# A change to a kernel

A Trainium2 kernel in Tile. Each change is traced through the code before it is run; then its result is given, and at the end why.

## The inputs

From the reference program:

~~~python
D_MODEL = 2048
BATCH = 1
SEQ = 256
DEPTH = 1
DEC_BATCH = 8
DEC_SEQ = 4
PAST_LEN = 2048
PAGE_SIZE = 128
D_MIX = 2 * D_MODEL
D_SSD = D_MIX // 2
SSD_HEAD_DIM = 64
SSD_HEADS = D_SSD // SSD_HEAD_DIM
SSD_GROUPS = 4
SSD_STATE = 128
SSD_CHUNK = 128
CONV_W = 4
CONV_DIM = D_SSD + 2 * SSD_GROUPS * SSD_STATE
D_CM = D_MIX - D_SSD
CM_GROUPS = 16
CM_GROUP_DIM = D_CM // CM_GROUPS
CM_CHUNK = 128
D_FF = -(-(8 * D_MODEL) // (3 * 256)) * 256
D_PLE = 256
D_IN = 2 * D_SSD + 2 * SSD_GROUPS * SSD_STATE + SSD_HEADS + 2 * D_CM
EPS = 1e-6
kernel_name = "hybrid_ssd_chunkmlp_decoder_step"
_first_inputs = setup_inputs
~~~

The reference program's inputs, by name, type and shape:

~~~text
x_prompt: float32 [1, 256, 2048]
x_sample: float32 [8, 4, 2048]
state_ssm: float32 [1, 8, 32, 64, 128]
state_conv: float32 [1, 8, 3, 3072]
p_prompt: float32 [1, 1, 256, 256]
p_sample: float32 [1, 8, 4, 256]
g_mix: float32 [1, 2048]
w_in: float32 [1, 2048, 9248]
conv_w: float32 [1, 4, 3072]
conv_b: float32 [1, 3072]
dt_bias: float32 [1, 32]
a_log: float32 [1, 32]
d_skip: float32 [1, 32]
g_ssd: float32 [1, 2048]
g_cm: float32 [1, 2048]
w_s: float32 [1, 16, 128, 128]
b_s: float32 [1, 16, 128]
w_out: float32 [1, 4096, 2048]
g_ffn: float32 [1, 2048]
w_gate: float32 [1, 2048, 5632]
w_up: float32 [1, 2048, 5632]
w_down: float32 [1, 5632, 2048]
g_pg: float32 [1, 2048]
w_pg: float32 [1, 2048, 2048]
w_ple: float32 [1, 256, 2048]
g_final: float32 [2048]
~~~

## The kernel

This version passes the check below.

~~~python
import math
from contextlib import ExitStack
import numpy as np
import concourse.bass as bass
import concourse.tile as tile
from concourse import mybir
from concourse._compat import with_exitstack
F32 = mybir.dt.float32
F32R = mybir.dt.float32r
I32 = mybir.dt.int32
AF = mybir.ActivationFunctionType
ALU = mybir.AluOpType
PSUM = bass.MemoryType.PSUM
P = 128
NT = 288
KD = 16
EPS = 1e-6
NSLAB = 72
GELU_A = math.sqrt(0.044715)
GELU_B = math.sqrt(2.0 / math.pi)
V_MIX, V_FFN, V_PG, V_FIN, V_SSD, V_CM, V_DSK, V_CB, V_CW = 0, 16, 32, 48, 64, 80, 96, 112, 136
NVEC = 232
C_T1, C_U, C_I, C_I4, C_RM, C_TS, C_US, C_BM = 0, 128, 256, 384, 416, 424, 552, 680
NCST = 936
@with_exitstack
def hybrid_step(ctx: ExitStack, tc: tile.TileContext, xT, wa, wd, wple, pT, vec, cst, wdt, dtal,
                sconv, h0T, wsT, wsS, bsP, bsS,
                o_y, o_ssmp, o_conv, o_ssms, o_v):
    nc = tc.nc
    cp = ctx.enter_context(tc.tile_pool(name="const", bufs=1))
    st = ctx.enter_context(tc.tile_pool(name="stream", bufs=3))
    sp = ctx.enter_context(tc.tile_pool(name="slabs", bufs=NSLAB))
    box = dict(pool=sp, tag="slab", bufs=NSLAB)
    pa = ctx.enter_context(tc.tile_pool(name="pacc", bufs=3, space=PSUM))
    pb = ctx.enter_context(tc.tile_pool(name="pbig", bufs=5, space=PSUM))
    def slab(dt=F32, name="slab"):
        return sp.tile([P, NT], dt, tag="slab", name=name)
    def tmp(name):
        return box["pool"].tile([P, NT], F32, tag=box["tag"], name=name, bufs=box["bufs"])
    def big(name="pb"):
        return pb.tile([P, 512], F32, tag="pb", name=name)
    def small(shape, name, bufs=1, dt=F32):
        return cp.tile(shape, dt, tag=name, name=name, bufs=bufs)
    def r3(ap, b):
        return ap.rearrange("p (a b) -> p a b", b=b)
    def bc_in(ap, n):
        return ap.unsqueeze(2).to_broadcast([ap.shape[0], ap.shape[1], n])
    def bc_mid(ap, n):
        return ap.unsqueeze(1).to_broadcast([ap.shape[0], n, ap.shape[1]])
    def f32(ap):
        return ap.bitcast(F32)
    def rsqrt_compact(ss, n, eps, name):
        x = small([P, 3], name + "x")
        y = small([P, 3], name + "y")
        t = small([P, 3], name + "t")
        nc.vector.tensor_scalar(x, ss, 1.0 / n, eps, op0=ALU.mult, op1=ALU.add)
        nc.vector.tensor_scalar(t.bitcast(I32), x.bitcast(I32), 1, None, op0=ALU.logical_shift_right)
        nc.vector.tensor_scalar(y.bitcast(I32), t.bitcast(I32), -1, 0x5F3759DF, op0=ALU.mult, op1=ALU.add)
        for _ in range(3):
            nc.vector.tensor_mul(t, y, y)
            nc.vector.scalar_tensor_tensor(t, t, -0.5, x, op0=ALU.mult, op1=ALU.mult)
            nc.vector.scalar_tensor_tensor(y, t, 1.5, y, op0=ALU.add, op1=ALU.mult)
        return y
    def rep4(pool, ap, eng=None):
        r = pool.tile([P, P], F32, tag="rep4", name="rep4", bufs=2 if pool is cp else 5)
        (eng or nc.gpsimd).tensor_copy(r3(r, 32), bc_mid(ap, 4))
        return r
    def rstd_compact(acc, n, eps, name):
        accs = acc if isinstance(acc, list) else [acc]
        ps = big()
        for c in range(3):
            for i, a in enumerate(accs):
                lhs = a[:, c * P:(c + 1) * P] if c < 2 else rep4(cp, a[:, 256:288], nc.vector)
                nc.tensor.matmul(ps[:, c:c + 1], lhsT=lhs, rhs=ones[:, 0:1], start=i == 0, stop=i == len(accs) - 1)
        return rsqrt_compact(ps[:, 0:3], n, eps, name)
    def bcast_tokens(r, keep_psum=False):
        ps = big()
        for c in range(2):
            nc.tensor.matmul(ps[:, c * P:(c + 1) * P], lhsT=r[:, c:c + 1].to_broadcast([P, P]),
                             rhs=ident, start=True, stop=True)
        nc.tensor.matmul(ps[:, 256:288], lhsT=r[0:32, 2:3].to_broadcast([32, P]),
                         rhs=ident[0:32, 0:32], start=True, stop=True)
        if keep_psum:
            return ps[:, :NT]
        o = slab(name="rs")
        nc.scalar.copy(o, ps[:, :NT])
        return o
    class SumSq:
        def __init__(self):
            self.acc = None
        def add(self, x, scratch=None):
            s = scratch if scratch is not None else tmp("sq") if self.acc is not None else slab(name="sq")
            nc.scalar.activation(s, x, AF.Square)
            if self.acc is None:
                self.acc = s
            else:
                nc.gpsimd.tensor_add(self.acc, self.acc, s)
    def split(x, gain=None, const=None, make=None):
        make = make or slab
        hi, lo = make(F32R, "hi"), make(F32R, "lo")
        if gain is not None:
            nc.scalar.activation(hi, x, AF.Identity, scale=gain)
            nc.vector.scalar_tensor_tensor(lo, x, gain, f32(hi), op0=ALU.mult, op1=ALU.subtract)
        elif const is not None:
            nc.scalar.activation(hi, x, AF.Copy, scale=const)
            nc.vector.scalar_tensor_tensor(lo, x, const, f32(hi), op0=ALU.mult, op1=ALU.subtract)
        else:
            nc.scalar.copy(hi, x)
            nc.vector.tensor_sub(lo, x, f32(hi))
        return hi, lo
    def load(src, k):
        raw = st.tile([P, 2048], F32, tag="raw", name="raw")
        nc.sync.dma_start(raw[:, :k * P], src.rearrange("p k m -> p (k m)"))
        return raw
    def split_w(raw, k0, n):
        w_hi = st.tile([P, 1024], F32R, tag="whi", name="whi")
        w_lo = st.tile([P, 1024], F32R, tag="wlo", name="wlo")
        a, b = w_hi[:, :n * P], w_lo[:, :n * P]
        r = raw[:, k0 * P:(k0 + n) * P]
        nc.scalar.copy(a, r)
        nc.vector.tensor_sub(b, r, f32(a))
        return w_hi, w_lo
    def mm3(ps, w, k, act, first, last):
        hi, lo = act
        wh, wl = w[0][:, k * P:(k + 1) * P], w[1][:, k * P:(k + 1) * P]
        nc.tensor.matmul(ps, lhsT=wh, rhs=hi, start=first, stop=False)
        nc.tensor.matmul(ps, lhsT=wh, rhs=lo, start=False, stop=False)
        nc.tensor.matmul(ps, lhsT=wl, rhs=hi, start=False, stop=last)
    def mtile(srcs, acts, loaded=None):
        ps = pa.tile([P, NT], F32, tag="acc", name="acc")
        total, at = len(acts), 0
        for src in srcs:
            k = src.shape[1]
            raw = loaded.pop(0) if loaded else load(src, k)
            for k0 in range(0, k, 8) if k > 11 else ((0, 6) if k > 8 else (0,)):
                n = min(8, k - k0) if k > 11 else ((6, k - 6)[k0 > 0] if k > 8 else k)
                w = split_w(raw, k0, n)
                for i in range(n):
                    mm3(ps, w, i, acts[at], at == 0, at == total - 1)
                    at += 1
        return ps
    vecs = small([P, NVEC], "vec")
    csts = small([P, NCST], "cst")
    dtals = small([P, 64], "dtal")
    scv = small([P, 24, 8, 3], "scv")
    cvo = small([P, 24, 9, 3], "cvo")
    ones = small([P, P], "ones")
    T1, U, ident = (csts[:, c:c + P] for c in (C_T1, C_U, C_I))
    I4 = csts[:, C_I4:C_I4 + 32]
    rmask = csts[:, C_RM:C_RM + 8]
    TsR, UsR = csts[0:32, C_TS:C_TS + P], csts[0:32, C_US:C_US + P]
    Ts, Us = TsR[:, 0:32], UsR[:, 0:32]
    bmask = csts[:, C_BM:C_BM + 256]
    def vcol(base, i):
        return vecs[:, base + i:base + i + 1]
    warm = small([P, 1], "warm")
    nc.gpsimd.memset(ones, 1.0)
    nc.scalar.activation(warm, ones[:, 0:1], AF.Exp)
    start = tc.tile_pool(name="start", bufs=1)
    s0 = start.__enter__()
    xin = [s0.tile([P, 4, NT], F32, name=f"xin{q}") for q in range(4)]
    wdts = s0.tile([P, KD, 32], F32, name="wdts")
    gw = s0.tile([P, KD, 32], F32, name="gw")
    cwh = small([P, 120], "cwh")
    wu = big("warm")
    for _ in range(14):
        nc.tensor.matmul(wu[:, 0:P], lhsT=ones, rhs=ones, start=True, stop=True)
    nc.scalar.dma_start(vecs, vec)
    first = []
    for q in range(4):
        nc.sync.dma_start(xin[q], xT[:, 4 * q:4 * q + 4])
        raw = st.tile([P, 2048], F32, tag="raw", name="raw")
        nc.sync.dma_start(raw[:, 0:1024].rearrange("p (m k) -> p m k", m=2),
                          wa[0:2, :, 4 * q:4 * q + 4].rearrange("m p k j -> p m (k j)"))
        first.append(raw)
        if q == 0:
            nc.sync.dma_start(wdts, wdt)
    w2 = load(wa[2], KD)
    nc.sync.dma_start(csts, cst)
    nc.sync.dma_start(dtals, dtal)
    nc.sync.dma_start(scv, sconv)
    xk = [xin[k // 4][:, k % 4] for k in range(KD)]
    n_act = []
    ps01 = [pa.tile([P, NT], F32, tag="acc", name="acc") for _ in range(2)]
    pdt = big("pdt")
    for q in range(4):
        n_act += [split(xk[k], gain=vcol(V_MIX, k)) for k in range(4 * q, 4 * q + 4)]
        w = split_w(first[q], 0, 8)
        for m in range(2):
            for k in range(4):
                mm3(ps01[m], w, 4 * m + k, n_act[4 * q + k], q == 0 and k == 0, q == 3 and k == 3)
        if q == 0:
            nc.vector.tensor_mul(gw, wdts, bc_in(vecs[:, V_MIX:V_MIX + 16], 32))
        for k in range(4):
            nc.tensor.matmul(pdt[32 * k:32 * k + 32, 0:NT], lhsT=gw[:, 4 * q + k], rhs=xk[4 * q + k],
                             start=q == 0, stop=q == 3, tile_position=(0, 32 * k))
    nc.vector.tensor_scalar_mul(cwh, vecs[:, V_CB:V_CB + 120], 0.5)
    def x_sumsq():
        sq = [s0.tile([P, 4, NT], F32, name=f"sq{q}") for q in range(4)]
        for q in range(4):
            nc.scalar.activation(sq[q], xin[q], AF.Square)
            if q % 2:
                nc.vector.tensor_add(sq[q - 1], sq[q - 1], sq[q])
        a = sq[0]
        nc.vector.tensor_add(a, a, sq[2])
        nc.vector.tensor_add(a[:, 0:2], a[:, 0:2], a[:, 2:4])
        nc.vector.tensor_add(a[:, 0], a[:, 0], a[:, 1])
        return a[:, 0]
    dt = small([P, 3, 32], "dt")
    dtA = small([P, 3, 32], "dtA")
    dtAh = small([P, 3, 32], "dtAh", dt=F32R)
    dtAl = small([P, 3, 32], "dtAl", dt=F32R)
    Ur = small([P, P], "Ur", dt=F32R)
    dec = small([P, 3, 32], "dec")
    Etm = small([P, 2, 32], "Etm")
    dec1 = small([P, 32], "dec1")
    decS = small([P, 8, 32], "decS")
    rs_box = {}
    def norm_work():
        rs_box["r"] = rstd_compact(x_sumsq(), 2048.0, EPS, "rm")
    def dt_work():
        df = s0.tile([P, 384], F32, name="dtf")
        nc.scalar.copy(df[:, 0:NT], pdt[:, 0:NT])
        nc.vector.tensor_copy(r3(df[:, NT:384], 32), bc_mid(df[:, 256:288], 3))
        pd = big("pd")
        for c in range(3):
            nc.tensor.matmul(pd[:, 32 * c:32 * c + 32], lhsT=df[:, c * P:(c + 1) * P], rhs=I4, start=True, stop=True)
        x, t, w, s = (small([P, 3, 32], "dtw" + n) for n in "xtws")
        for c in range(3):
            nc.vector.scalar_tensor_tensor(x[:, c], pd[:, 32 * c:32 * c + 32], rs_box["r"][:, c:c + 1],
                                           dtals[:, 0:32], op0=ALU.mult, op1=ALU.add)
        nc.vector.scalar_tensor_tensor(t, x, -1.0, x, op0=ALU.mult, op1=ALU.max)
        nc.scalar.activation(t, t, AF.Exp, scale=-1.0)
        nc.vector.tensor_scalar_add(w, t, 2.0)
        nc.vector.reciprocal(w, w)
        nc.vector.tensor_mul(w, w, t)
        nc.vector.tensor_mul(s, w, w)
        nc.vector.tensor_scalar_mul(t, s, 1.0 / 17.0)
        for j in (15, 13, 11, 9, 7, 5, 3):
            nc.vector.scalar_tensor_tensor(t, t, 1.0 / j, s, op0=ALU.add, op1=ALU.mult)
        nc.vector.scalar_tensor_tensor(t, t, 1.0, w, op0=ALU.add, op1=ALU.mult)
        nc.vector.tensor_scalar_max(x, x, 0.0)
        nc.vector.scalar_tensor_tensor(dt, t, 2.0, x, op0=ALU.mult, op1=ALU.add)
        ea = small([P, 32], "ea")
        nc.scalar.activation(ea, dtals[:, 32:64], AF.Exp)
        nc.vector.scalar_tensor_tensor(dtA, dt, -1.0, bc_mid(ea, 3), op0=ALU.mult, op1=ALU.mult)
        nc.vector.tensor_copy(dtAh, dtA)
        nc.vector.tensor_sub(dtAl, dtA, f32(dtAh))
        nc.scalar.copy(Ur, U)
    def decay_work():
        ps = big("pdec")
        nc.tensor.matmul(ps[:, 0:64], lhsT=U, rhs=dtA[:, 0:2], start=True, stop=True)
        nc.tensor.matmul(ps[:, 64:96], lhsT=UsR, rhs=dtA[0:32, 2], start=True, stop=True)
        nc.tensor.matmul(ps[:, 96:128], lhsT=T1, rhs=dtA[:, 1], start=True, stop=True)
        nc.tensor.matmul(ps[:, 128:160], lhsT=TsR, rhs=dtA[0:32, 2], start=True, stop=True)
        nc.tensor.matmul(ps[:, 160:192], lhsT=ones, rhs=dtA[:, 1], start=True, stop=True)
        nc.scalar.activation(dec.rearrange("p a b -> p (a b)"), ps[:, 0:96], AF.Exp)
        nc.scalar.activation(Etm.rearrange("p a b -> p (a b)"), ps[:, 96:160], AF.Exp)
        nc.scalar.activation(dec1, ps[:, 160:192], AF.Exp)
    def decay_sample():
        ps = big("pdec")
        for b in range(8):
            nc.tensor.matmul(ps[:, 192 + 32 * b:224 + 32 * b], lhsT=rmask[0:32, b:b + 1].to_broadcast([32, P]),
                             rhs=dtA[0:32, 2], start=True, stop=True)
        nc.scalar.activation(decS.rearrange("p a b -> p (a b)"), ps[:, 192:448], AF.Exp)
    sd_box = {}
    ssd_done = set()
    conv = {}
    def conv_tile(i, ps):
        rs = rs_box["rs"]
        cb = st.tile([P, 315], F32, tag="cbuf", name="cbuf", bufs=2)
        pr, sa = cb[:, 0:259], cb[:, 259:315].rearrange("p (b t) -> p b t", t=7)
        nc.gpsimd.memset(pr[:, 0:3], 0.0)
        nc.gpsimd.tensor_copy(sa[:, :, 0:3], scv[:, i])
        nc.vector.tensor_mul(pr[:, 3:259], ps[:, 0:256], rs[:, 0:256])
        nc.vector.tensor_mul(sa[:, :, 3:7], r3(ps[:, 256:288], 4), r3(rs[:, 256:288], 4))
        nc.gpsimd.tensor_copy(cvo[:, i, 0], pr[:, 256:259])
        nc.gpsimd.tensor_copy(cvo[:, i, 1:9], sa[:, :, 4:7])
        a, t = slab(name="cva"), slab(name="cvt")
        asm = r3(a[:, 256:288], 4)
        wt = [cwh[:, 24 + 4 * i + j:25 + 4 * i + j] for j in range(4)]
        nc.scalar.activation(a[:, 0:256], pr[:, 0:256], AF.Identity, scale=wt[0], bias=cwh[:, i:i + 1])
        nc.gpsimd.tensor_scalar(asm, sa[:, :, 0:4], wt[0], cwh[:, i:i + 1], op0=ALU.mult, op1=ALU.add)
        for j in range(1, 4):
            nc.vector.scalar_tensor_tensor(a[:, 0:256], pr[:, j:j + 256], wt[j], a[:, 0:256],
                                           op0=ALU.mult, op1=ALU.add)
            nc.vector.scalar_tensor_tensor(asm, sa[:, :, j:j + 4], wt[j], asm, op0=ALU.mult, op1=ALU.add)
        nc.scalar.activation(t, a, AF.Tanh)
        nc.vector.scalar_tensor_tensor(a, t, 1.0, a, op0=ALU.add, op1=ALU.mult)
        conv[i] = a
    def ssd_group(g):
        sd = sd_box["pool"]
        def T(shape, name, bufs=1, dtp=F32):
            return sd.tile(shape, dtp, tag=name, name=name, bufs=bufs)
        xs = [conv[4 * g + j] for j in range(4)]
        Bf, Cf = conv.pop(16 + g), conv.pop(20 + g)
        hs = slice(8 * g, 8 * g + 8)
        def cols(ap, c):
            return ap[:, c * P:(c + 1) * P]
        def make_R(c, hb):
            rh, rl = T([P, 512], "Rh", 2, F32R), T([P, 512], "Rl", 1, F32R)
            k = 8 * g + 4 * hb
            nc.gpsimd.tensor_mul(r3(rh, P), bc_mid(T1, 4), bc_in(f32(dtAh[:, c, k:k + 4]), P))
            for i in range(4):
                nc.scalar.activation(cols(rl, i), T1, AF.Identity, scale=f32(dtAl[:, c, k + i:k + i + 1]))
            return rh, rl
        def seg(R):
            ps = big()
            nc.tensor.matmul(ps, lhsT=Ur, rhs=R[0], start=True, stop=False)
            nc.tensor.matmul(ps, lhsT=Ur, rhs=R[1], start=False, stop=True)
            M = T([P, 512], "M", 4)
            nc.scalar.activation(M, ps, AF.Exp)
            return M
        def mask(M, c):
            nc.vector.tensor_mul(r3(M, P), r3(M, P), bc_mid(cbm[:, c], 4))
        def x_tm(src, c):
            ps = big()
            for j in range(4):
                nc.tensor.transpose(cols(ps, j), src[j], ident)
            xd = T([P, 512], "xdt", 3)
            nc.vector.tensor_mul(r3(xd, 64), r3(ps, 64), bc_in(dt[:, c, hs], 64))
            xw = T([P, 512], "xw", 2)
            nc.gpsimd.tensor_mul(r3(xw, 64), r3(xd, 64), bc_in(dec[:, c, hs], 64))
            return xd, xw
        def y_chunk(c, xd, M, yoE):
            py = big()
            for j in range(4):
                for e in range(2):
                    h = 2 * j + e
                    nc.tensor.matmul(py[64 * e:64 * e + 64, j * P:(j + 1) * P], lhsT=xd[:, h * 64:h * 64 + 64],
                                     rhs=cols(M[h // 4], h % 4), start=True, stop=yoE is None)
                if yoE is not None:
                    nc.tensor.matmul(cols(py, j), lhsT=cols(yoE, j), rhs=ident, start=False, stop=True)
            for j in range(4):
                o = cols(xs[j], c)
                nc.vector.scalar_tensor_tensor(o, o, vcol(V_DSK, 4 * g + j), cols(py, j), op0=ALU.mult, op1=ALU.add)
        def scaled(ps, e):
            o = T([P, 512], "yoE", 1)
            nc.vector.tensor_mul(r3(o, 64), r3(ps, 64), bc_in(Etm[:, e, hs], 64))
            return o
        def new_states(q):
            for i in range(4):
                b = 4 * q + i
                bm = T([P, P], "bm", 4, F32R)
                nc.scalar.activation(bm, f32(bst), AF.Identity, scale=rmask[:, b:b + 1])
                ps = big()
                nc.tensor.matmul(ps, lhsT=bm, rhs=xst, start=True, stop=True)
                nc.vector.tensor_add(h0[q][:, i], h0[q][:, i], ps)
            nc.gpsimd.dma_start(o_ssms[g, q], h0[q])
        def decay_h0(q):
            for i in range(4):
                hh = h0[q][:, i]
                nc.gpsimd.tensor_mul(r3(hh, 64), r3(hh, 64), bc_in(decS[:, 4 * q + i, hs], 64))
        h0 = []
        for q in range(2):
            t = T([P, 4, 512], "h0", 2)
            nc.gpsimd.dma_start(t, h0T[g, q])
            h0.append(t)
        brep = rep4(sd, Bf[:, 256:288])
        R0 = [make_R(0, hb) for hb in range(2)]
        xrep = [rep4(sd, xs[j][:, 256:288]) for j in range(4)]
        yield
        ps = big()
        for c in range(2):
            nc.tensor.matmul(cols(ps, c), lhsT=cols(Bf, c), rhs=cols(Cf, c), start=True, stop=True)
        nc.tensor.matmul(ps[0:32, 256:288], lhsT=Bf[:, 256:288], rhs=Cf[:, 256:288], start=True, stop=True)
        cbm = T([P, 2, P], "cbm")
        cbs = T([32, 32], "cbs")
        nc.vector.tensor_mul(cbm, r3(ps[:, 0:256], P), bc_mid(T1, 2))
        nc.vector.tensor_mul(cbs, ps[0:32, 256:288], Ts)
        M0 = [seg(r) for r in R0]
        ps = big()
        for c in range(2):
            nc.tensor.transpose(cols(ps, c), cols(Bf, c), ident)
        nc.tensor.transpose(cols(ps, 2), brep, ident)
        btm = T([P, 256], "btm")
        nc.scalar.copy(btm, ps[:, 0:256])
        bst = T([P, P], "bst", dtp=F32R)
        nc.scalar.copy(bst, ps[:, 256:384])
        nc.vector.tensor_sub(bst[64:128], ps[64:128, 256:384], f32(bst[64:128]))
        xd0, xw0 = x_tm([cols(x, 0) for x in xs], 0)
        R1 = [make_R(1, hb) for hb in range(2)]
        for m in M0:
            mask(m, 0)
        yield
        M1 = [seg(r) for r in R1]
        xd1, xw1 = x_tm([cols(x, 1) for x in xs], 1)
        ps = big()
        nc.tensor.matmul(ps, lhsT=cols(btm, 0), rhs=xw0, start=True, stop=True)
        S = T([P, 512], "S")
        nc.scalar.copy(S, ps)
        for m in M1:
            mask(m, 1)
        Rs = T([32, 8, 32], "Rs")
        nc.gpsimd.tensor_mul(Rs, bc_mid(Ts, 8), bc_in(dtA[0:32, 2, hs], 32))
        yield
        y_chunk(0, xd0, M0, None)
        ps = big()
        nc.tensor.matmul(ps, lhsT=cols(Cf, 1), rhs=S, start=True, stop=True)
        yoE = scaled(ps, 0)
        nc.gpsimd.tensor_mul(r3(S, 64), r3(S, 64), bc_in(dec1[:, hs], 64))
        ps = big()
        nc.tensor.matmul(ps, lhsT=cols(btm, 1), rhs=xw1, start=True, stop=True)
        nc.vector.tensor_add(S, S, ps)
        nc.gpsimd.dma_start(o_ssmp[:, 512 * g:512 * g + 512], S)
        ps = big()
        nc.tensor.matmul(ps[0:32, 0:256], lhsT=Us, rhs=Rs.rearrange("p a b -> p (a b)"), start=True, stop=True)
        Msm = T([32, 8, 32], "Msm")
        nc.scalar.activation(Msm.rearrange("p a b -> p (a b)"), ps[0:32, 0:256], AF.Exp)
        xdr, xwr = x_tm(xrep, 2)
        Cb = T([P, 8, 32], "Cb")
        nc.gpsimd.tensor_mul(Cb, bc_mid(Cf[:, 256:288], 8), bmask.rearrange("p (a b) -> p a b", b=32))
        nc.gpsimd.tensor_mul(Msm, Msm, bc_mid(cbs, 8))
        yield
        y_chunk(1, xd1, M1, yoE)
        po = big()
        for b in (0, 2, 4, 6, 1, 3, 5, 7):
            q = 32 * (b // 2)
            nc.tensor.matmul(po[q:q + 32, :], lhsT=Cb[:, b], rhs=h0[b // 4][:, b % 4], start=b % 2 == 0,
                             stop=b % 2 == 1, tile_position=(0, q))
        yoS = scaled(po, 1)
        xst = T([P, 512], "xst", dtp=F32R)
        nc.scalar.copy(xst, xwr)
        for q in (32, 96):
            nc.gpsimd.tensor_sub(xst[q:q + 32], xwr[q:q + 32], f32(xst[q:q + 32]))
        decay_h0(0)
        yield
        py = big()
        for j in range(4):
            for e in range(2):
                h = 2 * j + e
                nc.tensor.matmul(py[64 * e:64 * e + 64, j * 32:j * 32 + 32], lhsT=xdr[0:32, h * 64:h * 64 + 64],
                                 rhs=Msm[:, h], start=True, stop=False, tile_position=(0, 64 * e))
            nc.tensor.matmul(py[:, j * 32:j * 32 + 32], lhsT=cols(yoS, j), rhs=I4, start=False, stop=True)
        for j in range(4):
            o = xs[j][:, 256:288]
            nc.vector.scalar_tensor_tensor(o, o, vcol(V_DSK, 4 * g + j), py[:, j * 32:j * 32 + 32],
                                           op0=ALU.mult, op1=ALU.add)
        new_states(0)
        decay_h0(1)
        yield
        new_states(1)
        ssd_done.add(g)
    ycat = [None] * 32
    def z_tile(i, ps, grp):
        zr, t = slab(name="zr"), slab(name="zt")
        nc.vector.tensor_mul(zr, ps, rs_box["rs"])
        nc.scalar.activation(t, zr, AF.Tanh, scale=0.5)
        nc.vector.scalar_tensor_tensor(zr, t, 1.0, zr, op0=ALU.add, op1=ALU.mult)
        y = conv[i]
        nc.gpsimd.tensor_mul(y, y, zr)
        grp.add(y, scratch=t)
    def y_norm_a(g, grp):
        return g, rstd_compact(grp.acc, 512.0, 4.0 * EPS, "rg")
    def y_norm_b(g, r):
        rb = bcast_tokens(r)
        for j in range(4):
            i = 4 * g + j
            y = conv.pop(i)
            nc.vector.tensor_mul(y, y, rb)
            ycat[i] = split(y, gain=vcol(V_SSD, i))
    def gelu2(ps):
        v, t = slab(name="ge"), tmp("gt")
        nc.vector.tensor_mul(v, ps, rs_box["rs"])
        nc.scalar.activation(t, v, AF.Square, scale=GELU_A)
        nc.vector.scalar_tensor_tensor(t, t, 1.0, v, op0=ALU.add, op1=ALU.mult)
        nc.scalar.activation(t, t, AF.Tanh, scale=GELU_B)
        nc.vector.scalar_tensor_tensor(v, t, 1.0, v, op0=ALU.add, op1=ALU.mult)
        return v, t
    vS = small([P, KD, 32], "vS")
    sS_box = [None]
    vv = {}
    ss = {}
    def v_tile(i, ps, nv):
        v, t = gelu2(ps)
        nv.add(v, scratch=t)
        nc.gpsimd.tensor_scalar_mul(vS[:, i], v[:, 256:288], vcol(V_CM, i))
        nc.gpsimd.tensor_scalar_mul(v[:, 0:256], v[:, 0:256], vcol(V_CM, i))
        vv[i] = v
    def spatial_weights(mp):
        bss = mp.tile([P, KD, 4], F32, name="bss")
        wss = mp.tile([P, KD, 4, 4], F32, name="wss")
        w = mp.tile([P, KD, P], F32, name="wsr")
        b = mp.tile([P, KD, P], F32, name="bsr")
        nc.gpsimd.dma_start(bss, bsS)
        nc.gpsimd.dma_start(wss, wsS)
        nc.gpsimd.dma_start(w, wsT)
        nc.gpsimd.dma_start(b.rearrange("p a b -> p (a b)"), bsP[0:1].partition_broadcast(P))
        nc.gpsimd.tensor_mul(w, w, bc_mid(T1, KD))
        return bss, wss, w, b
    def spatial(nv, mp, bss, wss, w, b):
        sS = sS_box[0] = mp.tile([P, KD, 32], F32, name="sS")
        r = rstd_compact(nv.acc, 2048.0, 4.0 * EPS, "rv")
        vts = {}
        def to_tokens(g):
            v = vv.pop(g)
            ps = big()
            for c in range(2):
                nc.tensor.transpose(ps[:, c * P:(c + 1) * P], v[:, c * P:(c + 1) * P], ident)
            vts[g] = slab(name="vt")
            nc.vector.tensor_mul(r3(vts[g][:, 0:256], P), r3(ps[:, 0:256], P), bc_in(r[:, 0:2], P))
        def mix(g):
            vt = vts.pop(g)
            ps = big()
            for c in range(2):
                nc.tensor.matmul(ps[:, c * P:(c + 1) * P], lhsT=vt[:, c * P:(c + 1) * P], rhs=w[:, g],
                                 start=True, stop=True)
            ss[g] = slab(name="s")
            nc.vector.tensor_add(r3(ss[g][:, 0:256], P), r3(ps[:, 0:256], P), bc_mid(b[:, g], 2))
        yield
        for g in range(2):
            to_tokens(g)
        rb = bcast_tokens(r)
        nc.vector.tensor_mul(vS, vS, bc_mid(rb[:, 256:288], KD))
        nc.gpsimd.dma_start(o_v, vS)
        v4 = vS.rearrange("p g (b t) -> p g b t", t=4)
        s4 = sS.rearrange("p g (b t) -> p g b t", t=4)
        tm = mp.tile([P, KD, 8], F32, name="tm")
        for t in range(4):
            o = s4[:, :, :, t]
            for s_ in range(t + 1):
                nc.gpsimd.tensor_mul(tm, v4[:, :, :, s_], bc_in(wss[:, :, t, s_], 8))
                nc.gpsimd.tensor_add(o, tm, o if s_ else bc_in(bss[:, :, t], 8))
        yield
        for g in range(2, KD, 2):
            mix(g - 2)
            to_tokens(g)
            mix(g - 1)
            to_tokens(g + 1)
            yield
        mix(KD - 2)
        mix(KD - 1)
    def u_tile(i, u):
        s = ss.pop(i)
        nc.gpsimd.tensor_copy(s[:, 256:288], sS_box[0][:, i])
        nc.gpsimd.tensor_mul(u, u, s)
        ycat[16 + i] = split(u, const=0.5)
    side = []
    def advance(n=1):
        for _ in range(n):
            while side:
                try:
                    next(side[0])
                    break
                except StopIteration:
                    side.pop(0)
    order = []
    for g in range(4):
        order += [16 + g, 20 + g] + list(range(4 * g, 4 * g + 4))
    wait = []
    for m, i in enumerate(order):
        ps = ps01[m] if m < 2 else mtile([wa[m]], n_act, [w2] if m == 2 else None)
        if m == 0:
            norm_work()
        if m == 2:
            rs_box["rs"] = bcast_tokens(rs_box["r"])
        wait.append((i, ps))
        if m >= 2:
            for t in wait:
                conv_tile(*t)
            wait = []
        if m == 2:
            dt_work()
            start.__exit__(None, None, None)
            sd_pool = tc.tile_pool(name="ssd", bufs=1)
            sd_box["pool"] = sd_pool.__enter__()
        if m == 3:
            decay_work()
        if m == 4:
            decay_sample()
        if i < 16 and i % 4 == 3:
            side.append(ssd_group(i // 4))
        advance(1)
    nc.gpsimd.dma_start(o_conv, cvo)
    pend = None
    for g in range(4):
        grp = SumSq()
        for j in range(4):
            i = 4 * g + j
            ps = mtile([wa[24 + i]], n_act)
            advance(1)
            while g not in ssd_done:
                advance(1)
            z_tile(i, ps, grp)
            if j == 1 and pend:
                mid = y_norm_a(*pend)
            if j == 2 and pend:
                y_norm_b(*mid)
        pend = (g, grp)
    advance(100)
    nv = SumSq()
    for i in range(2):
        ps = mtile([wa[56 + i]], n_act)
        v_tile(i, ps, nv)
        if i == 0:
            mid = y_norm_a(*pend)
    y_norm_b(*mid)
    sd_pool.__exit__(None, None, None)
    hp = ctx.enter_context(tc.tile_pool(name="hp", bufs=1))
    h = hp.tile([P, KD, NT], F32, name="h")
    mlp_pool = tc.tile_pool(name="mlp", bufs=1)
    mp = mlp_pool.__enter__()
    sw = spatial_weights(mp)
    box.update(pool=hp, tag="tmp", bufs=9)
    for q in range(4):
        nc.gpsimd.dma_start(h[:, 4 * q:4 * q + 4], xT[:, 4 * q:4 * q + 4])
    for m in range(KD):
        ps = mtile([wa[40 + m]], ycat[:16])
        nc.vector.tensor_add(h[:, m], h[:, m], ps)
    for i in range(2, KD):
        ps = mtile([wa[56 + i]], n_act)
        v_tile(i, ps, nv)
    side.append(spatial(nv, mp, *sw))
    us = []
    for i in range(KD):
        ps = mtile([wa[72 + i]], n_act)
        us.append(gelu2(ps)[0])
        advance(1)
        while us and ss and i - len(us) + 1 in ss:
            k = i - len(us) + 1
            u_tile(k, us.pop(0))
    advance(100)
    for k in range(KD - len(us), KD):
        u_tile(k, us.pop(0))
    mlp_pool.__exit__(None, None, None)
    fp = ctx.enter_context(tc.tile_pool(name="ffn", bufs=12))
    def extra(dt, name):
        return fp.tile([P, NT], dt, tag="extra", name=name)
    nf = SumSq()
    f_act = []
    for m in range(KD):
        ps = mtile([wa[88 + m]], ycat[16:])
        nc.vector.tensor_add(h[:, m], h[:, m], ps)
        f_act.append(split(h[:, m], gain=vcol(V_FFN, m)))
        nf.add(h[:, m])
    ple = []
    def embedding():
        pin = hp.tile([P, 2, NT], F32, name="pin")
        nc.gpsimd.dma_start(pin, pT)
        p_act = [split(pin[:, k]) for k in range(2)]
        for q in range(2):
            raw = st.tile([P, 2048], F32, tag="raw", name="raw")
            nc.sync.dma_start(raw, wple[q])
            for c in range(2):
                w = split_w(raw, 8 * c, 8)
                for j in range(4):
                    ps = big()[:, 0:NT]
                    for k in range(2):
                        mm3(ps, w, 2 * j + k, p_act[k], k == 0, k == 1)
                    o = slab(name="ple")
                    nc.scalar.copy(o, ps)
                    ple.append(o)
    ng = SumSq()
    g_act = []
    rs = None
    for half in range(2):
        hid = []
        for m in range(22):
            mm = 22 * half + m
            pg = mtile([wa[104 + 2 * mm]], f_act)
            pu = None
            if rs is None:
                r = rstd_compact(nf.acc, 2048.0, EPS, "rf")
                pu = mtile([wa[105 + 2 * mm]], f_act)
                rs = bcast_tokens(r)
            G, t, u = tmp("G"), tmp("Gt"), tmp("Up")
            nc.vector.tensor_mul(G, pg, rs)
            nc.scalar.activation(t, G, AF.Tanh, scale=0.5)
            nc.vector.scalar_tensor_tensor(G, t, 1.0, G, op0=ALU.add, op1=ALU.mult)
            if pu is None:
                pu = mtile([wa[105 + 2 * mm]], f_act)
            nc.vector.scalar_tensor_tensor(u, pu, 0.5, rs, op0=ALU.mult, op1=ALU.mult)
            nc.gpsimd.tensor_mul(u, u, G)
            hid.append(split(u, make=extra if m >= 16 else None))
        for m in range(KD):
            ps = mtile([wd[half, m, :, 0:11], wd[half, m, :, 11:22]], hid)
            nc.vector.tensor_add(h[:, m], h[:, m], ps)
            if half == 1:
                g_act.append(split(h[:, m], gain=vcol(V_PG, m)))
                ng.add(h[:, m])
                if m == 9:
                    embedding()
    no = SumSq()
    wait, rs = [], None
    for m in range(KD):
        wait.append(mtile([wa[192 + m]], g_act))
        if m == 0:
            r = rstd_compact(ng.acc, 2048.0, EPS, "rp")
            continue
        if rs is None:
            rs = bcast_tokens(r)
        for k in range(m + 1 - len(wait), m + 1):
            ps = wait.pop(0)
            G = tmp("pgG")
            nc.vector.tensor_mul(G, ps, rs)
            nc.scalar.activation(G, G, AF.Tanh, scale=0.5)
            nc.vector.scalar_tensor_tensor(G, G, 1.0, ple[k], op0=ALU.add, op1=ALU.mult)
            nc.vector.scalar_tensor_tensor(h[:, k], G, 0.5, h[:, k], op0=ALU.mult, op1=ALU.add)
            if k < KD - 1:
                no.add(h[:, k], scratch=G)
            else:
                nc.scalar.activation(G, h[:, k], AF.Square)
            nc.gpsimd.tensor_scalar_mul(h[:, k], h[:, k], vcol(V_FIN, k))
    r = rstd_compact([no.acc, G], 2048.0, EPS, "ro")
    rs = bcast_tokens(r, keep_psum=True)
    rp = slab(name="rsb")
    nc.scalar.copy(rp, rs)
    for q in range(8):
        hq = h[:, 2 * q:2 * q + 2]
        if q % 3 == 2:
            nc.gpsimd.tensor_mul(hq, hq, bc_mid(rp, 2))
        else:
            nc.vector.tensor_mul(hq, hq, bc_mid(rs, 2))
        (nc.sync if q % 2 else nc.scalar).dma_start(o_y[:, 2 * q:2 * q + 2], hq)
def _consts():
    c = np.zeros((P, NCST), np.float32)
    i = np.arange(P)
    c[:, C_T1:C_T1 + P] = i[:, None] <= i[None, :]
    c[:, C_U:C_U + P] = i[:, None] > i[None, :]
    c[:, C_I:C_I + P] = i[:, None] == i[None, :]
    tok = i % 32
    c[:, C_I4:C_I4 + 32] = tok[:, None] == np.arange(32)[None, :]
    c[:, C_RM:C_RM + 8] = (tok // 4)[:, None] == np.arange(8)[None, :]
    a = np.arange(32)
    same = (a[:, None] // 4) == (tok[None, :] // 4)
    c[0:32, C_TS:C_TS + P] = same & (a[:, None] <= tok[None, :])
    c[0:32, C_US:C_US + P] = same & (a[:, None] > tok[None, :])
    c[:, C_BM:C_BM + 256] = ((a[None, :] // 4) == np.arange(8)[:, None]).reshape(1, 256)
    return c
def _tiles(w):
    k, m = w.shape
    return w.reshape(k // P, P, m // P, P).transpose(2, 1, 0, 3)
def _cols(v):
    return v.reshape(-1, P).T
def _layout(a):
    f = {k: np.asarray(v) for k, v in a.items()}
    x = np.concatenate([f["x_prompt"].reshape(256, 2048), f["x_sample"].reshape(32, 2048)])
    p = np.concatenate([f["p_prompt"].reshape(256, 256), f["p_sample"].reshape(32, 256)])
    w_in = f["w_in"][0]
    wi = _tiles(np.concatenate([w_in[:, :5120], w_in[:, 5152:]], axis=1))
    z, xbc, u, v = wi[0:16], wi[16:40], wi[40:56], wi[56:72]
    wo = f["w_out"][0]
    gu = np.stack([_tiles(f["w_gate"][0]), _tiles(f["w_up"][0])], axis=1).reshape(88, P, 16, P)
    xbc = xbc[[t for g in range(4) for t in [16 + g, 20 + g] + list(range(4 * g, 4 * g + 4))]]
    wa = np.concatenate([xbc, z, _tiles(wo[:2048]), v, u, _tiles(wo[2048:]), gu,
                         _tiles(f["w_pg"][0])])
    dn = f["w_down"][0]
    wd = np.stack([_tiles(dn[:2816]), _tiles(dn[2816:])])
    wple = _tiles(f["w_ple"][0]).reshape(2, 8, P, 2, P).transpose(0, 2, 1, 3, 4).reshape(2, P, 2048)
    cw = f["conv_w"][0].reshape(4, 24, P).transpose(2, 1, 0).reshape(P, 96)
    vec = np.concatenate([_cols(f["g_mix"][0]), _cols(f["g_ffn"][0]), _cols(f["g_pg"][0]), _cols(f["g_final"]),
                          _cols(f["g_ssd"][0]), _cols(f["g_cm"][0]), _cols(np.repeat(f["d_skip"][0], 64)),
                          _cols(f["conv_b"][0]), cw], axis=1)
    dtal = np.broadcast_to(np.concatenate([f["dt_bias"][0], f["a_log"][0]]), (P, 64))
    h0 = f["state_ssm"][0].transpose(3, 0, 1, 2).reshape(P, 2, 4, 4, 512).transpose(3, 1, 0, 2, 4)
    ws = f["w_s"][0]
    bs = f["b_s"][0]
    out = dict(
        xT=x.T.reshape(16, P, NT).transpose(1, 0, 2), wa=wa, wd=wd, wple=wple,
        pT=p.T.reshape(2, P, NT).transpose(1, 0, 2), vec=vec, cst=_consts(),
        wdt=w_in[:, 5120:5152].reshape(16, P, 32).transpose(1, 0, 2), dtal=dtal,
        sconv=f["state_conv"][0].reshape(8, 3, 24, P).transpose(3, 2, 0, 1), h0T=h0,
        wsT=ws.transpose(2, 0, 1), wsS=np.broadcast_to(ws[:, :4, :4], (P, 16, 4, 4)),
        bsP=bs.reshape(1, 2048), bsS=np.broadcast_to(bs[:, :4], (P, 16, 4)),
    )
    return {k: np.ascontiguousarray(v) for k, v in out.items()}
_INS = ["xT", "wa", "wd", "wple", "pT", "vec", "cst", "wdt", "dtal", "sconv", "h0T", "wsT", "wsS", "bsP", "bsS"]
_OUTS = [((P, 16, NT), "float32"), ((P, 2048), "float32"), ((P, 24, 9, 3), "float32"),
         ((4, 2, P, 4, 512), "float32"), ((P, 16, 32), "float32")]
def kernel(**inputs):
    import concourse.bacc as _bacc
    from concourse.bass_utils import run_bass_kernel_spmd as _run
    lay = _layout(inputs)
    nc = _bacc.Bacc("TRN2", target_bir_lowering=False, num_devices=1)
    arrays, args = {}, []
    for name in _INS:
        a = lay[name]
        arrays[f"in_{name}_dram"] = a
        args.append(nc.dram_tensor(f"in_{name}_dram", a.shape, mybir.dt.from_np(a.dtype), kind="ExternalInput").ap())
    for i, (shape, dtype) in enumerate(_OUTS):
        dt = mybir.dt.from_np(np.dtype(dtype))
        args.append(nc.dram_tensor(f"out_{i}_dram", shape, dt, kind="ExternalOutput").ap())
    with tile.TileContext(nc) as tc:
        hybrid_step(tc, *args)
    r = _run(nc, [arrays], core_ids=[0])
    y, ssmp, cv, ssms, v = (np.asarray(r.results[0][f"out_{i}_dram"]) for i in range(len(_OUTS)))
    y = y.transpose(2, 1, 0).reshape(NT, 2048)
    ssm_p = ssmp.reshape(P, 32, 64).transpose(1, 2, 0)[None, None]
    cv = cv.transpose(2, 3, 1, 0).reshape(9, 3, 3072)
    ssm_s = ssms.transpose(1, 3, 0, 4, 2).reshape(8, 4, 8, 64, P).reshape(8, 32, 64, P)[None]
    vs = v.transpose(2, 1, 0).reshape(8, 4, 2048)[None]
    return tuple(np.ascontiguousarray(t) for t in (
        y[:256].reshape(1, 256, 2048), y[256:].reshape(8, 4, 2048), ssm_p, cv[0:1][None], ssm_s, cv[1:][None], vs))
~~~

## The check

Each version is built for the chip and then run in the instruction-level simulator with its race detector on. The run must end, and the outputs must be finite and agree with the reference within bounds. A version can fail by a data race, a semaphore race, a deadlock, NaN or inf, wrong values, a read of memory that it has not written, or a refusal by the build. The simulator fills memory that was never written with NaN and refuses most reads of bytes that still belong to an earlier tile. Tile gives a tile its slot at its first write; tiles of one tag take their slots in the order in which the code first writes them, while other ready work may be reordered; a deadlock over slots is found when the kernel is built.

## Change 1, to the kernel above

~~~diff
--- before.py
+++ after.py
@@ -15,7 +15,7 @@
 NT = 288
 KD = 16
 EPS = 1e-6
-NSLAB = 72
+SLOTS = dict(ah=16, al=16, slab=34, rs=2, sacc=2, ta=2, td=2)
 GELU_A = math.sqrt(0.044715)
 GELU_B = math.sqrt(2.0 / math.pi)
 V_MIX, V_FFN, V_PG, V_FIN, V_SSD, V_CM, V_DSK, V_CB, V_CW = 0, 16, 32, 48, 64, 80, 96, 112, 136
@@ -29,14 +29,11 @@
     nc = tc.nc
     cp = ctx.enter_context(tc.tile_pool(name="const", bufs=1))
     st = ctx.enter_context(tc.tile_pool(name="stream", bufs=3))
-    sp = ctx.enter_context(tc.tile_pool(name="slabs", bufs=NSLAB))
-    box = dict(pool=sp, tag="slab", bufs=NSLAB)
+    sp = ctx.enter_context(tc.tile_pool(name="slabs", bufs=1))
     pa = ctx.enter_context(tc.tile_pool(name="pacc", bufs=3, space=PSUM))
     pb = ctx.enter_context(tc.tile_pool(name="pbig", bufs=5, space=PSUM))
-    def slab(dt=F32, name="slab"):
-        return sp.tile([P, NT], dt, tag="slab", name=name)
-    def tmp(name):
-        return box["pool"].tile([P, NT], F32, tag=box["tag"], name=name, bufs=box["bufs"])
+    def slab(dt=F32, name="slab", tag="slab"):
+        return sp.tile([P, NT], dt, tag=tag, name=name, bufs=SLOTS[tag])
     def big(name="pb"):
         return pb.tile([P, 512], F32, tag="pb", name=name)
     def small(shape, name, bufs=1, dt=F32):
@@ -49,11 +46,14 @@
         return ap.unsqueeze(1).to_broadcast([ap.shape[0], n, ap.shape[1]])
     def f32(ap):
         return ap.bitcast(F32)
-    def rsqrt_compact(ss, n, eps, name):
+    def rsqrt_compact(ss, n, eps, name, part=None):
         x = small([P, 3], name + "x")
         y = small([P, 3], name + "y")
         t = small([P, 3], name + "t")
-        nc.vector.tensor_scalar(x, ss, 1.0 / n, eps, op0=ALU.mult, op1=ALU.add)
+        if part is None:
+            nc.vector.tensor_scalar(x, ss, 1.0 / n, eps, op0=ALU.mult, op1=ALU.add)
+        else:
+            nc.vector.scalar_tensor_tensor(x, ss, 1.0 / n, part, op0=ALU.mult, op1=ALU.add)
         nc.vector.tensor_scalar(t.bitcast(I32), x.bitcast(I32), 1, None, op0=ALU.logical_shift_right)
         nc.vector.tensor_scalar(y.bitcast(I32), t.bitcast(I32), -1, 0x5F3759DF, op0=ALU.mult, op1=ALU.add)
         for _ in range(3):
@@ -65,14 +65,14 @@
         r = pool.tile([P, P], F32, tag="rep4", name="rep4", bufs=2 if pool is cp else 5)
         (eng or nc.gpsimd).tensor_copy(r3(r, 32), bc_mid(ap, 4))
         return r
-    def rstd_compact(acc, n, eps, name):
-        accs = acc if isinstance(acc, list) else [acc]
+    def sum_compact(acc):
         ps = big()
         for c in range(3):
-            for i, a in enumerate(accs):
-                lhs = a[:, c * P:(c + 1) * P] if c < 2 else rep4(cp, a[:, 256:288], nc.vector)
-                nc.tensor.matmul(ps[:, c:c + 1], lhsT=lhs, rhs=ones[:, 0:1], start=i == 0, stop=i == len(accs) - 1)
-        return rsqrt_compact(ps[:, 0:3], n, eps, name)
+            lhs = acc[:, c * P:(c + 1) * P] if c < 2 else rep4(cp, acc[:, 256:288], nc.vector)
+            nc.tensor.matmul(ps[:, c:c + 1], lhsT=lhs, rhs=ones[:, 0:1], start=True, stop=True)
+        return ps[:, 0:3]
+    def rstd_compact(acc, n, eps, name, part=None):
+        return rsqrt_compact(sum_compact(acc), n, eps, name, part)
     def bcast_tokens(r, keep_psum=False):
         ps = big()
         for c in range(2):
@@ -82,22 +82,26 @@
                          rhs=ident[0:32, 0:32], start=True, stop=True)
         if keep_psum:
             return ps[:, :NT]
-        o = slab(name="rs")
+        o = slab(name="rs", tag="rs")
         nc.scalar.copy(o, ps[:, :NT])
         return o
+    LONG = ("ah", "al")
     class SumSq:
         def __init__(self):
             self.acc = None
         def add(self, x, scratch=None):
-            s = scratch if scratch is not None else tmp("sq") if self.acc is not None else slab(name="sq")
+            if self.acc is None:
+                self.acc = slab(name="sacc", tag="sacc")
+                nc.scalar.activation(self.acc, x, AF.Square)
+                return
+            s = scratch if scratch is not None else slab(name="sq", tag="ta")
             nc.scalar.activation(s, x, AF.Square)
-            if self.acc is None:
-                self.acc = s
-            else:
-                nc.gpsimd.tensor_add(self.acc, self.acc, s)
-    def split(x, gain=None, const=None, make=None):
-        make = make or slab
-        hi, lo = make(F32R, "hi"), make(F32R, "lo")
+            nc.gpsimd.tensor_add(self.acc, self.acc, s)
+    def split(x, gain=None, const=None, make=None, tags=("slab", "slab")):
+        if make is None:
+            hi, lo = slab(F32R, "hi", tags[0]), slab(F32R, "lo", tags[1])
+        else:
+            hi, lo = make(F32R, "hi"), make(F32R, "lo")
         if gain is not None:
             nc.scalar.activation(hi, x, AF.Identity, scale=gain)
             nc.vector.scalar_tensor_tensor(lo, x, gain, f32(hi), op0=ALU.mult, op1=ALU.subtract)
@@ -184,7 +188,7 @@
     ps01 = [pa.tile([P, NT], F32, tag="acc", name="acc") for _ in range(2)]
     pdt = big("pdt")
     for q in range(4):
-        n_act += [split(xk[k], gain=vcol(V_MIX, k)) for k in range(4 * q, 4 * q + 4)]
+        n_act += [split(xk[k], gain=vcol(V_MIX, k), tags=LONG) for k in range(4 * q, 4 * q + 4)]
         w = split_w(first[q], 0, 8)
         for m in range(2):
             for k in range(4):
@@ -276,7 +280,7 @@
         nc.vector.tensor_mul(sa[:, :, 3:7], r3(ps[:, 256:288], 4), r3(rs[:, 256:288], 4))
         nc.gpsimd.tensor_copy(cvo[:, i, 0], pr[:, 256:259])
         nc.gpsimd.tensor_copy(cvo[:, i, 1:9], sa[:, :, 4:7])
-        a, t = slab(name="cva"), slab(name="cvt")
+        a, t = slab(name="cva"), slab(name="cvt", tag="ta")
         asm = r3(a[:, 256:288], 4)
         wt = [cwh[:, 24 + 4 * i + j:25 + 4 * i + j] for j in range(4)]
         nc.scalar.activation(a[:, 0:256], pr[:, 0:256], AF.Identity, scale=wt[0], bias=cwh[:, i:i + 1])
@@ -443,7 +447,7 @@
         ssd_done.add(g)
     ycat = [None] * 32
     def z_tile(i, ps, grp):
-        zr, t = slab(name="zr"), slab(name="zt")
+        zr, t = slab(name="zr", tag="td"), slab(name="zt", tag="ta")
         nc.vector.tensor_mul(zr, ps, rs_box["rs"])
         nc.scalar.activation(t, zr, AF.Tanh, scale=0.5)
         nc.vector.scalar_tensor_tensor(zr, t, 1.0, zr, op0=ALU.add, op1=ALU.mult)
@@ -459,22 +463,22 @@
             y = conv.pop(i)
             nc.vector.tensor_mul(y, y, rb)
             ycat[i] = split(y, gain=vcol(V_SSD, i))
-    def gelu2(ps):
-        v, t = slab(name="ge"), tmp("gt")
+    def gelu2(ps, v):
+        t = slab(name="gt", tag="ta")
         nc.vector.tensor_mul(v, ps, rs_box["rs"])
         nc.scalar.activation(t, v, AF.Square, scale=GELU_A)
         nc.vector.scalar_tensor_tensor(t, t, 1.0, v, op0=ALU.add, op1=ALU.mult)
         nc.scalar.activation(t, t, AF.Tanh, scale=GELU_B)
         nc.vector.scalar_tensor_tensor(v, t, 1.0, v, op0=ALU.add, op1=ALU.mult)
         return v, t
-    vS = small([P, KD, 32], "vS")
+    vS_box = [None]
     sS_box = [None]
     vv = {}
     ss = {}
     def v_tile(i, ps, nv):
-        v, t = gelu2(ps)
+        v, t = gelu2(ps, slab(name="ge"))
         nv.add(v, scratch=t)
-        nc.gpsimd.tensor_scalar_mul(vS[:, i], v[:, 256:288], vcol(V_CM, i))
+        nc.gpsimd.tensor_scalar_mul(vS_box[0][:, i], v[:, 256:288], vcol(V_CM, i))
         nc.gpsimd.tensor_scalar_mul(v[:, 0:256], v[:, 0:256], vcol(V_CM, i))
         vv[i] = v
     def spatial_weights(mp):
@@ -489,6 +493,7 @@
         nc.gpsimd.tensor_mul(w, w, bc_mid(T1, KD))
         return bss, wss, w, b
     def spatial(nv, mp, bss, wss, w, b):
+        vS = vS_box[0]
         sS = sS_box[0] = mp.tile([P, KD, 32], F32, name="sS")
         r = rstd_compact(nv.acc, 2048.0, 4.0 * EPS, "rv")
         vts = {}
@@ -586,8 +591,18 @@
                 mid = y_norm_a(*pend)
             if j == 2 and pend:
                 y_norm_b(*mid)
+            if j == 0 and g == 3:
+                advance(100)
+                sd_pool.__exit__(None, None, None)
+                hp = ctx.enter_context(tc.tile_pool(name="hp", bufs=1))
+                h = hp.tile([P, KD, NT], F32, name="h")
+                mlp_pool = tc.tile_pool(name="mlp", bufs=1)
+                mp = mlp_pool.__enter__()
+                vS_box[0] = mp.tile([P, KD, 32], F32, name="vS")
+                for q in range(4):
+                    nc.gpsimd.dma_start(h[:, 4 * q:4 * q + 4], xT[:, 4 * q:4 * q + 4])
+                sw = spatial_weights(mp)
         pend = (g, grp)
-    advance(100)
     nv = SumSq()
     for i in range(2):
         ps = mtile([wa[56 + i]], n_act)
@@ -595,15 +610,6 @@
         if i == 0:
             mid = y_norm_a(*pend)
     y_norm_b(*mid)
-    sd_pool.__exit__(None, None, None)
-    hp = ctx.enter_context(tc.tile_pool(name="hp", bufs=1))
-    h = hp.tile([P, KD, NT], F32, name="h")
-    mlp_pool = tc.tile_pool(name="mlp", bufs=1)
-    mp = mlp_pool.__enter__()
-    sw = spatial_weights(mp)
-    box.update(pool=hp, tag="tmp", bufs=9)
-    for q in range(4):
-        nc.gpsimd.dma_start(h[:, 4 * q:4 * q + 4], xT[:, 4 * q:4 * q + 4])
     for m in range(KD):
         ps = mtile([wa[40 + m]], ycat[:16])
         nc.vector.tensor_add(h[:, m], h[:, m], ps)
@@ -614,7 +620,7 @@
     us = []
     for i in range(KD):
         ps = mtile([wa[72 + i]], n_act)
-        us.append(gelu2(ps)[0])
+        us.append(gelu2(ps, hp.tile([P, NT], F32, tag="u", name="u", bufs=4))[0])
         advance(1)
         while us and ss and i - len(us) + 1 in ss:
             k = i - len(us) + 1
@@ -623,7 +629,7 @@
     for k in range(KD - len(us), KD):
         u_tile(k, us.pop(0))
     mlp_pool.__exit__(None, None, None)
-    fp = ctx.enter_context(tc.tile_pool(name="ffn", bufs=12))
+    fp = ctx.enter_context(tc.tile_pool(name="ffn", bufs=10))
     def extra(dt, name):
         return fp.tile([P, NT], dt, tag="extra", name=name)
     nf = SumSq()
@@ -631,13 +637,17 @@
     for m in range(KD):
         ps = mtile([wa[88 + m]], ycat[16:])
         nc.vector.tensor_add(h[:, m], h[:, m], ps)
-        f_act.append(split(h[:, m], gain=vcol(V_FFN, m)))
+        f_act.append(split(h[:, m], gain=vcol(V_FFN, m), tags=LONG))
         nf.add(h[:, m])
     ple = []
     def embedding():
-        pin = hp.tile([P, 2, NT], F32, name="pin")
-        nc.gpsimd.dma_start(pin, pT)
-        p_act = [split(pin[:, k]) for k in range(2)]
+        def keep(dt, name):
+            return hp.tile([P, NT], dt, tag="u", name=name, bufs=4)
+        p_act = []
+        for k in range(2):
+            pin = hp.tile([P, NT], F32, tag="g2", name="pin", bufs=3)
+            nc.gpsimd.dma_start(pin, pT[:, k])
+            p_act.append(split(pin, make=keep))
         for q in range(2):
             raw = st.tile([P, 2048], F32, tag="raw", name="raw")
             nc.sync.dma_start(raw, wple[q])
@@ -647,7 +657,7 @@
                     ps = big()[:, 0:NT]
                     for k in range(2):
                         mm3(ps, w, 2 * j + k, p_act[k], k == 0, k == 1)
-                    o = slab(name="ple")
+                    o = fp.tile([P, NT], F32, tag="ple", name="ple", bufs=16)
                     nc.scalar.copy(o, ps)
                     ple.append(o)
     ng = SumSq()
@@ -663,7 +673,8 @@
                 r = rstd_compact(nf.acc, 2048.0, EPS, "rf")
                 pu = mtile([wa[105 + 2 * mm]], f_act)
                 rs = bcast_tokens(r)
-            G, t, u = tmp("G"), tmp("Gt"), tmp("Up")
+            G = hp.tile([P, NT], F32, tag="g2", name="G", bufs=3)
+            t, u = slab(name="Gt", tag="ta"), slab(name="Up", tag="td")
             nc.vector.tensor_mul(G, pg, rs)
             nc.scalar.activation(t, G, AF.Tanh, scale=0.5)
             nc.vector.scalar_tensor_tensor(G, t, 1.0, G, op0=ALU.add, op1=ALU.mult)
@@ -671,12 +682,12 @@
                 pu = mtile([wa[105 + 2 * mm]], f_act)
             nc.vector.scalar_tensor_tensor(u, pu, 0.5, rs, op0=ALU.mult, op1=ALU.mult)
             nc.gpsimd.tensor_mul(u, u, G)
-            hid.append(split(u, make=extra if m >= 16 else None))
+            hid.append(split(u, make=extra if m >= 17 else None))
         for m in range(KD):
             ps = mtile([wd[half, m, :, 0:11], wd[half, m, :, 11:22]], hid)
             nc.vector.tensor_add(h[:, m], h[:, m], ps)
             if half == 1:
-                g_act.append(split(h[:, m], gain=vcol(V_PG, m)))
+                g_act.append(split(h[:, m], gain=vcol(V_PG, m), tags=LONG))
                 ng.add(h[:, m])
                 if m == 9:
                     embedding()
@@ -691,19 +702,22 @@
             rs = bcast_tokens(r)
         for k in range(m + 1 - len(wait), m + 1):
             ps = wait.pop(0)
-            G = tmp("pgG")
+            G = hp.tile([P, NT], F32, tag="g2", name="G", bufs=3)
             nc.vector.tensor_mul(G, ps, rs)
             nc.scalar.activation(G, G, AF.Tanh, scale=0.5)
             nc.vector.scalar_tensor_tensor(G, G, 1.0, ple[k], op0=ALU.add, op1=ALU.mult)
             nc.vector.scalar_tensor_tensor(h[:, k], G, 0.5, h[:, k], op0=ALU.mult, op1=ALU.add)
             if k < KD - 1:
                 no.add(h[:, k], scratch=G)
+                if k == KD - 2:
+                    part = small([P, 3], "part")
+                    nc.vector.tensor_scalar(part, sum_compact(no.acc), 1.0 / 2048.0, EPS, op0=ALU.mult, op1=ALU.add)
             else:
                 nc.scalar.activation(G, h[:, k], AF.Square)
             nc.gpsimd.tensor_scalar_mul(h[:, k], h[:, k], vcol(V_FIN, k))
-    r = rstd_compact([no.acc, G], 2048.0, EPS, "ro")
+    r = rstd_compact(G, 2048.0, EPS, "ro", part)
     rs = bcast_tokens(r, keep_psum=True)
-    rp = slab(name="rsb")
+    rp = slab(name="rsb", tag="rs")
     nc.scalar.copy(rp, rs)
     for q in range(8):
         hq = h[:, 2 * q:2 * q + 2]
@@ -780,7 +794,7 @@
     for i, (shape, dtype) in enumerate(_OUTS):
         dt = mybir.dt.from_np(np.dtype(dtype))
         args.append(nc.dram_tensor(f"out_{i}_dram", shape, dt, kind="ExternalOutput").ap())
-    with tile.TileContext(nc) as tc:
+    with tile.TileContext(nc, schedule_with_timeline_sim=True) as tc:
         hybrid_step(tc, *args)
     r = _run(nc, [arrays], core_ids=[0])
     y, ssmp, cv, ssms, v = (np.asarray(r.results[0][f"out_{i}_dram"]) for i in range(len(_OUTS)))
~~~

### Trace

1. The diff, in order.
- `SLOTS` replaces 72 shared slabs: ah 16, al 16, slab 34, rs 2, sacc 2, ta 2, td 2.
- `slab` takes a tag, and `tmp` and `box` go.
- `rsqrt_compact` gains `part`; `sum_compact` is split out.
- `bcast_tokens` writes tag rs; `SumSq` starts in sacc and takes its own scratch from ta; `split` takes tags.
- `n_act`, `f_act` and `g_act` go to ah/al; `cvt`, `zt` and `Gt` to ta; `zr` and `Up` to td.
- `gelu2` gets its `v` passed in; `vS` moves to the mlp pool.
- `hp`, `h`, `mlp` and the spatial weights open at g == 3, j == 0.
- `u` (4) and `g2` (3) are new hp tags; `ple` (16) joins ffn, and extra drops from 12 to 10.
- hid switches to `extra` at m >= 17.
- The final norm uses `part`, and the TileContext takes `schedule_with_timeline_sim=True`.

2. Space, in bytes per partition, since the pools look full. Slabs: 90 - 16 = 74 tiles, 74 * 1152 = 85248. Stream: raw 24576, whi and wlo 24576, cbuf 2560, together 51712. Const without `vS`, small tiles padded to 32: about 17984. The ssd pool: Rh 4096, Rl 2048, M 8192, xdt 6144, xw 4096, yoE 2048, bm 2048, h0 16384, rep4 2560, S and xst 4096, the rest 5760, together 57472. Sum 212416, against about 212,800: it fits with about 400 left. FFN stage: hp 18432 + 7 * 1152 = 26496; ffn 26 * 1152 = 29952; with the rest 211392. That fits also. In the mlp stage the pool is 22272, smaller than ffn. The Trainium skill gives about 208 KiB usable on trn2, so the sums sit just under it.

3. New operands. `scalar_tensor_tensor(x, ss, 1.0 / n, part, ...)` has one PSUM input, `ss`, and one SBUF input, `part`. The Trainium skill's PSUM page allows VectorE at most one PSUM tensor input, so this is legal. `part` = sum/2048 + EPS, and x = G-sum/2048 + part, the same mean as before. `part` is written when k == KD - 2, before the last call reads it.

4. `vS_box[0]` is set at g == 3, j == 0; the first `v_tile` comes after the z loop, so the name exists. `h` is loaded from `xT` there and first added to at `wa[40 + m]`. `sd_pool.__exit__` follows `advance(100)`, which empties `side`. No use of a missing name appears.

5. Small tags. ta: `conv_tile` holds one `t`; `z_tile` holds one, dead after the accumulator add. td: `zr` dies at `tensor_mul(y, y, zr)`. sacc: group g's accumulator is started at j = 0 while group g - 1's is still read at j = 1, so two are live; `nv` starts when only group 3's remains. rs: `rs_box["rs"]` plus one `rb` makes two. All within their counts.

6. ah/al: `n_act` has 16 pairs, last read by the u tiles at `wa[72 + i]`; `f_act` takes slots afterwards. `g_act` is written in the second down projection, after the last gate and up `mtile` has read `f_act`. This closes.

7. Tag slab, conv stage: 24 `cva` tiles at most, under 34. For hid: `m >= 17` puts 17 pairs, 34 tiles, in slab and 5 pairs, 10 tiles, in extra, each exactly full; `u` itself is in td, so nothing else needs a slab there.

8. Tag slab, y normalisation. `y_norm_b` does `y = conv.pop(i)`, multiplies in place, then `ycat[i] = split(y, gain=vcol(V_SSD, i))` with default tags ("slab", "slab"). So each tile takes two slabs and gives back one. By group 0's end: 12 conv + 8 = 20. Group 1: 8 + 16 = 24. Group 2: 4 + 24 = 28. Bf and Cf are released by then, because their last reads, in `ssd_group`, come earlier in the code.

9. Group 3 is run after `for i in range(2): ... v_tile(i, ps, nv)`. Each `v_tile` takes `slab(name="ge")`, kept in `vv`, so 30 are live before `y_norm_b(*mid)`.
- j = 0: hi 31, lo 32, y12 released, 31.
- j = 1: 33 at peak, then 32.
- j = 2: 34 at peak, then 33.
- j = 3: live are ycat 0..14 (30), v0 and v1 (2), y15 (1), 33 in all. hi takes the 34th. lo needs a 35th.

10. Could y15 free its slot first? lo's first write is `nc.vector.scalar_tensor_tensor(lo, x, gain, f32(hi), ...)`, and x is y15. The release of y15 waits on that very instruction, which waits for the slot.

11. Could a ycat tile be released first? Each is read by all sixteen `mtile([wa[40 + m]], ycat[:16])`. Even m = 0 needs ycat[15]'s lo to finish, and pacc has three banks, so m = 3 cannot begin until an accumulator is drained. No ycat tile reaches its last read.

12. Could v0 or v1 be released first? Their readers are the transposes in `spatial`, each into a `pb` tile. These come after the `pb` tile of `rstd_compact(nv.acc, ...)`, which needs the accumulator over all 16 v tiles. v tiles 2 to 15 are slab tiles written after lo in tag order. The path returns to lo. Reordering ready work does not help: the v tiles' first writes precede `y_norm_b` in the code. hi15 is read by lo's instruction as well.

13. Remaining places. Later u tiles: about 17 + i slabs while `spatial` runs and 33 at the end, with s freed before hi is written; under 34. `us` holds at most three, under 4. `embedding` uses four `u` slots for two pairs, after the gelu tiles are dead. `ple` holds 16 for 16.

14. Weighing. Space, operands, names and the other tags close. The slab tag comes up one short at ycat[15]'s lo: 35 tiles must be live at once in 34 slots, and none of the 34 holders can be released before the write that waits. This is independent of schedule and is met while the build allocates slots. The timeline option's effect is not printed, but ordering cannot supply a slot. The forecast is a slot deadlock found at build.

Verdict before the run: it deadlocks (chance of passing: 6 in 100).

### Result

The version deadlocked.

~~~text
DeadlockException: Deadlock detected!
Tile lo_4577 (needed by I-4579, InstTensorScalarPtr from kernel.py::107) is waiting for a slot of tag 'slab' of pool 'slabs' (bufs=34); all of that tag's slots are held by cva_2880, ge_4452, ge_4543, hi_3655, hi_3660, hi_3665, hi_3670, hi_3970, hi_3975, hi_3980, hi_3985, hi_4307, hi_4312, hi_4317, hi_4322, hi_4561, hi_4566, hi_4571, hi_4576, lo_3656, lo_3661, lo_3666, lo_3671, lo_3971, lo_3976, lo_3981, lo_3986, lo_4308, lo_4313, lo_4318, lo_4323, lo_4562, lo_4567, lo_4572.
Tile whi_4763 (needed by I-4765, InstTensorCopy from kernel.py::124) is waiting for a slot of tag 'whi' (without tag= or offset=, a tile's tag is its name) of pool 'stream' (bufs=3); all of that tag's slots are held by whi_4611, whi_4671, whi_4731.
Tile raw_4941 (needed by I-4942, InstDMACopy from kernel.py::117) is waiting for a slot of tag 'raw' (without tag= or offset=, a tile's tag is its name) of pool 'stream' (bufs=3); all of that tag's slots are held by raw_4761, raw_4821, raw_4881.
If the tiles on a line above must be live at the same time, raise bufs= for their tag or give some of them another tag.
  line 797, in kernel: with tile.TileContext(nc, schedule_with_timeline_sim=True) as tc:
~~~

## Trying a fix

Step 9 found it: `lo_4577` is ycat[15]'s lo, and the 34 `slab` holders are 16 hi, 15 lo, `ge_4452`, `ge_4543` and `cva_2880`. The repair must remove one holder; writing the second `ge` after `y_norm_b` does so without more space.

~~~diff
--- before.py
+++ after.py
@@ -607,8 +607,9 @@
     for i in range(2):
         ps = mtile([wa[56 + i]], n_act)
+        if i == 1:
+            y_norm_b(*mid)
         v_tile(i, ps, nv)
         if i == 0:
             mid = y_norm_a(*pend)
-    y_norm_b(*mid)
     for m in range(KD):
         ps = mtile([wa[40 + m]], ycat[:16])
~~~

At the last lo the live slabs are 31 ycat tiles, one `ge` and y15: 33, so lo takes the 34th. Its instruction then frees y15, and the second `ge` takes that slot. `v_tile(2)` can wait for `ycat[:16]`, whose readers are earlier in the code. The accumulator held meanwhile is one of three. No space is added. The tag is exactly full, and the untested later stages could hide another fault, chiefly in `u`, `extra` or the space total. Chance of passing: 85 in 100.

The patched version passed the check.

The run confirms that writing the second `ge` after `y_norm_b` closes the shortage; the patched version was not run on a chip. The patch cures the fault. It gives up the second `v_tile` going ahead of group 3's normalisation. "must remove one holder" is too strong: a 35th slot would also do, but needs 1152 bytes where step 2 leaves about 400. Another place to mend is a different tag for that `ge`.

## Why change 1 failed

The rule is the one in The check: tiles of one tag are first written in code order. Once all slots of the tag are held, the next tile waits until one is released. `split` writes both of its tiles before `y` is free, so each `ycat` pair needs two slots ahead of the one it returns. Before the change this order was the same, but 72 slots shared by every use of the tag left room for the early `ge` tiles.

On a chip. The build stops while the instructions are being ordered, so no program exists and nothing reaches a chip.

The trace in hindsight. The forecast of the trace was right. Step 9 decided it, with the holders at j = 3, and steps 10 to 12 closed each way a slot could come back.

Step 13 is false in one number: "33 at the end". With s freed before hi is written, u tile 15 leaves 30 earlier `ycat` tiles plus its own 2, which is 32; the formula 17 + i also gives 32. The bound of 34 still holds.

The pass of the patched version shows that the pools of step 2 fit, and that the new operands of step 3, the exactly full `hid` tags of step 7 and the timeline option left open in step 14 do no harm in the check, since the patch alters none of them.

To carry over. When a shared slot pool is split into tags sized to the expected peak, count the live tiles wherever new slots are taken, above all where a source is freed only after them, and include tiles of a later phase that are written earlier in the code. Then check whether any holder can be released without the write that waits.
